# A change to a kernel

A Trainium2 kernel in Tile for eight cores. Each change is traced through the code before it is run; then its result is given, and at the end why.

## The inputs

From the reference program:

~~~python
D_MODEL = 1024
BATCH = 1
SEQ = 512
DEPTH = 2
HEAD_DIM = 64
ROPE_THETA = 10000.0
EPS = 1e-6
NEG = -1e30
D_FF = 4 * D_MODEL
N_MEM = 256
MEM_HEADS = 4
NSA_HEADS = 12
NSA_KV_HEADS = 3
NSA_GQA = NSA_HEADS // NSA_KV_HEADS
CMP_BLOCK = 32
CMP_STRIDE = 16
CMP_HIDDEN = 256
SEL_BLOCK = 64
SEL_TOPK = 16
WINDOW = 512
NSA_Q_BLOCK = 32
SEL_FORCE = 1e9
DIL_PATTERNS = ((128, 1), (512, 4), (2048, 16))
N_DIL_GROUPS = 3
DIL_SLOTS = 8
DIL_Q_BLOCK = 64
N_A_LAYERS = DEPTH // 2
N_B_LAYERS = DEPTH - N_A_LAYERS
MEM_W = MEM_HEADS * HEAD_DIM
A_Q = NSA_HEADS * HEAD_DIM
A_KV = NSA_KV_HEADS * HEAD_DIM
A_GATES = 3 * NSA_HEADS
A_IN = A_Q + 6 * A_KV + MEM_W + A_GATES
A_OUT = A_Q + MEM_W
A_SPLITS = (A_Q, A_Q + A_KV, A_Q + 2 * A_KV, A_Q + 3 * A_KV, A_Q + 4 * A_KV, A_Q + 5 * A_KV, A_Q + 6 * A_KV, A_Q + 6 * A_KV + MEM_W)
B_Q = N_DIL_GROUPS * DIL_SLOTS * HEAD_DIM
B_IN = B_Q + MEM_W
B_OUT = DIL_SLOTS * HEAD_DIM + MEM_W
SHARED_KV = 2 * DIL_SLOTS * HEAD_DIM
~~~

The reference program's inputs, by name, type and shape, before any split over the cores:

~~~text
x: bfloat16 [1, 512, 1024]
mem: bfloat16 [1, 256, 1024]
attn_norm: bfloat16 [2, 1024]
mlp_norm: bfloat16 [2, 1024]
w_up: bfloat16 [2, 1024, 4096]
w_down: bfloat16 [2, 4096, 1024]
mem_norm: bfloat16 [2, 1024]
w_mem_kv: bfloat16 [2, 1024, 512]
mem_q_norm: bfloat16 [2, 64]
mem_k_norm: bfloat16 [2, 64]
a_w_in: bfloat16 [1, 1024, 2212]
a_w_out: bfloat16 [1, 1024, 1024]
a_q_norm: bfloat16 [1, 64]
a_k_norm: bfloat16 [1, 3, 64]
a_cmp_pos: bfloat16 [1, 2, 32, 64]
a_cmp_w1: bfloat16 [1, 2, 2048, 256]
a_cmp_b1: bfloat16 [1, 2, 256]
a_cmp_w2: bfloat16 [1, 2, 256, 64]
a_cmp_b2: bfloat16 [1, 2, 64]
kv_norm: bfloat16 [1024]
w_kv_shared: bfloat16 [1024, 1024]
kv_k_norm: bfloat16 [64]
b_w_in: bfloat16 [1, 1024, 1792]
b_w_out: bfloat16 [1, 768, 1024]
b_q_norm: bfloat16 [1, 3, 64]
~~~

## The kernel

This version passes the check below. Parts that the changes do not touch are left out, as marked.

~~~python
import numpy as np
import concourse.bass as bass
from concourse import mybir
BF = mybir.dt.bfloat16
F32 = mybir.dt.float32
FR = mybir.dt.float32r
I32 = mybir.dt.int32
OP = mybir.AluOpType
AF = mybir.ActivationFunctionType
AX = mybir.AxisListType.X
AXES = ("core_a", "core_b", "hbm")
GROUPS = [list(range(8))]
NEG = -1e30
NEG2 = -(2.0 ** 100)
EPS = 1e-6
# ... lines 16 to 21 left out
def _tables():
# ... lines 23 to 37 left out
    kp16 = (8 * np.arange(16)[None, :] + rho[:, None]).reshape(-1)
    keyposA = (128 * np.arange(4)[:, None] + kp16[None, :]).reshape(-1)
    n = np.arange(32)
    cend = 16 * n + 31
    for c in range(8):
        t = np.concatenate([8 * j + rho[c], 8 * j + rho[c]])
        rope[c] = cs(t)
        maskt[c] = np.where(keyposA[None, :] <= t[:64, None], 0, NEG2).reshape(64, 4, 128)
        ok = (cend[None, :] <= t[:, None]) & (n < 31)[None, :]
        cmq[c] = np.where(ok, 0, NEG)
        for g in range(3):
            cmk[c, 32 * g:32 * g + 32, g] = np.where(ok[:64].T, 0, NEG)
        flag[c, :, 0] = t >= 31
        ropec[c] = cs(cend[(12 * c + np.arange(12)) % 32])
    s2, jj = np.divmod(np.arange(128), 64)
    bandq = np.zeros((128, 4, 512), np.float32)
    bandk = np.zeros((128, 4, 512), np.float32)
    tq = keypos
    for i in range(4):
        ti = 8 * jj + i + 4 * s2
        d = ti[:, None] - keypos[None, :]
        bandq[:, i] = np.where((d >= 0) & (d <= 128), 0, NEG)
        d = tq[None, :] - ti[:, None]
        bandk[:, i] = np.where((d >= 0) & (d <= 128), 0, NEG)
    t0 = 8 * jj + 4 * s2
    d = t0[:, None] - t0[None, :]
    m1 = np.where(d >= 0, 0, NEG)
    m2 = np.where((d >= 0) & (d % 16 == 0), 0, NEG)
    m12q = np.concatenate([m1, m2], 1)
    m12k = np.concatenate([m1.T, m2.T], 1)
    return dict(rope=rope, maskt=maskt, cmq=cmq, cmk=cmk, flag=flag, ropec=ropec,
                bandq=bandq, bandk=bandk, m12q=m12q, m12k=m12k)
def kernel(tc, ins, outs):
    nc = tc.nc
    from contextlib import ExitStack
    with ExitStack() as es:
        cst = es.enter_context(tc.sbuf_pool(name="cst", bufs=1))
        wk = es.enter_context(tc.sbuf_pool(name="wk", bufs=2))
        pp = es.enter_context(tc.psum_pool(name="pp", bufs=8))
        _body(tc, nc, ins, outs, cst, wk, pp)
def _body(tc, nc, ins, outs, cst, wk, pp):
    V, S, G, T, SP = nc.vector, nc.scalar, nc.gpsimd, nc.tensor, nc.sync
    dbg = globals().get("_dbg", lambda *a: None)
    out = outs[0]
    np_bf = mybir.dt.np(BF)
    tb = _tables()
    f32_tabs = ("rope", "flag", "ropec", "maskt")
    dram = {k: nc.inline_tensor(v.astype(np.float32 if k in f32_tabs else np_bf), name="tab_" + k) for k, v in tb.items()}
    ident_d = nc.inline_tensor(np.eye(128, dtype=np.float32).astype(np_bf), name="tab_ident")
    sel_d = nc.inline_tensor(np.tile(np.eye(12, dtype=np.float32), (8, 1)), name="tab_sel")
    oneh = np.zeros((128, 256), np.float32)
    oneh[0, :128] = 1
    oneh[1, 128:] = 1
    oneh_d = nc.inline_tensor(oneh.astype(np_bf), name="tab_oneh")
# ... lines 92 to 98 left out
    def ps(name="b", dt=F32, n=512):
        return pp.tile([128, n], dt, name=name, tag="b")
# ... lines 101 to 103 left out
    def bcl(ap, n):
        return ap.unsqueeze(2).to_broadcast([ap.shape[0], ap.shape[1], n])
    def bcast(dst, src, repeat=None, rearrange=None, sizes=None):
        with tc.collective(replica_groups=GROUPS, shared_outs=[dst], sems=1) as cc:
            (r,) = cc.sems
            inc = cc.remote_dma_broadcast_einops(dst, src, remote_sem=r, repeat=repeat, rearrange=rearrange, sizes=sizes)
            cc.wait_inc(r, inc, acquire=[dst])
# ... lines 111 to 118 left out
    def load(gate, out, in_, depth=3):
# ... lines 120 to 124 left out
        chain.append(d)
# ... lines 126 to 130 left out
    idb = cst.tile([128, 128], BF, name="idb")
    S.dma_start(out=idb[:], in_=ident_d[:, :])
# ... lines 133 to 135 left out
    S.dma_start(out=grow[0:16, :], in_=ins["attn_norm"][:, :].rearrange("l (k p) -> (l k) p", p=128))
    S.dma_start(out=grow[16:32, :], in_=ins["mlp_norm"][:, :].rearrange("l (k p) -> (l k) p", p=128))
    S.dma_start(out=grow[32:40, :], in_=ins["kv_norm"][:].rearrange("(k p) -> k p", p=128))
    S.dma_start(out=grow[40:56, :], in_=ins["mem_norm"][:, :].rearrange("l (k p) -> (l k) p", p=128))
# ... lines 140 to 150 left out
    for i, (nm, g) in enumerate(gains):
# ... lines 152 to 156 left out
    w1r = cst.tile([64, 2, 2, 2, 256], FR, name="w1r", tag="w1r")
# ... lines 158 to 164 left out
    wq = cst.tile([128, 8, 1060], BF, name="wq", tag="W2")
    for h in range(2):
        SP.dma_start(out=wq[:, 4 * h:4 * h + 4, 0:768], in_=awin[:, 4 * h:4 * h + 4, 0:768])
        SP.dma_start(out=wq[:, 4 * h:4 * h + 4, 768:1060], in_=awin[:, 4 * h:4 * h + 4, 1920:2212])
    memx = cst.tile([32, 1024], BF, name="memx", tag="xb")
    SP.dma_start(out=memx[:], in_=ins["mem"][0])
    sel96 = cst.tile([96, 12], FR, name="sel96")
    SP.dma_start(out=sel96[:].bitcast(F32), in_=sel_d[:, :])
    b1 = cst.tile([4, 128], BF, name="b1")
    SP.dma_start(out=b1[:], in_=ins["a_cmp_b1"][0].rearrange("i (h p) -> (i h) p", p=128))
# ... lines 175 to 183 left out
    KT = cst.tile([128, 24, 128], FR, name="KT", tag="KT")
    flag = cst.tile([128, 1], F32, name="flag")
    SP.dma_start(out=flag[:], in_=dyn(dram["flag"]))
    oneh = cst.tile([128, 256], BF, name="oneh")
    SP.dma_start(out=oneh[:], in_=oneh_d[:, :])
# ... lines 189 to 197 left out
    wmem = [cst.tile([128, 8, 512], BF, name=f"wmem{l}", tag=f"M{l}") for l in range(2)]
    def load_wmem(gate):
        for l in range(2):
            for h in range(2):
                load(gate, wmem[l][:, 4 * h:4 * h + 4], ins["w_mem_kv"][l].rearrange("(k p) n -> p k n", p=128)[:, 4 * h:4 * h + 4])
# ... lines 203 to 207 left out
    def load_mlp(l, gate):
        wup.append(cst.tile([128, 8, 512], BF, name=f"wup{l}", tag="M0"))
        wdn.append(cst.tile([128, 4, 1024], BF, name=f"wdn{l}", tag="M1"))
# ... lines 211 to 216 left out
    idr = cst.tile([128, 128], FR, name="idr")
    V.tensor_copy(idr[:], idb[:])
    onesb = cst.tile([128, 128], BF, name="onesb")
    V.memset(onesb[:], 1.0)
    hall = cst.tile([128, 3072], FR, name="hall", tag="PT")
    kc4 = hall[0:64, 0:768].rearrange("p (i a n) -> p i a n", i=2, a=4)
    hidp = hall[0:96, 768:1280]
    hidg = hall[0:96, 1280:1792]
    G.memset(hall[0:64, 0:768].bitcast(F32), 0.0)
    gps = ps("gps", BF)
    T.transpose(gps[:, 0:56], grow[:], idb[0:56, 0:56])
    gT = cst.tile([128, 56], F32, name="gT")
    V.tensor_copy(gT[:], gps[:, 0:56])
    def gcol(i):
        return gT[:, 8 * i:8 * i + 8]
# ... lines 232 to 236 left out
    def mk_tab(a, b, i, rp, p0, p1):
        G.tensor_tensor(out=a[p0:p1], in0=rp[p0:p1, 0:64], in1=gall[p0:p1, i, :], op=OP.mult)
        G.tensor_tensor(out=b[p0:p1, 0:32], in0=rp[p0:p1, 64:96], in1=gall[p0:p1, i, 32:64], op=OP.mult)
        G.tensor_tensor(out=b[p0:p1, 32:64], in0=rp[p0:p1, 96:128], in1=gall[p0:p1, i, 0:32], op=OP.mult)
# ... lines 241 to 251 left out
    for nm in ("mq0", "mq1"):
        t = cst.tile([128, 64], F32, name="g_" + nm)
        G.tensor_copy(t[:], gall[:, GV[nm], :])
        mqg.append(t)
    def rsqrt(v, p, n):
        t = wk.tile([128, n], I32, name=f"rq_t{n}")
        y = wk.tile([128, n], F32, name=f"rq_y{n}")
        a = wk.tile([128, n], F32, name=f"rq_a{n}")
        V.tensor_scalar(out=t[0:p], in0=v.bitcast(I32), scalar1=1, scalar2=None, op0=OP.logical_shift_right)
        V.tensor_scalar(out=y[0:p].bitcast(I32), in0=t[0:p], scalar1=-1, scalar2=0x5F3759DF, op0=OP.mult, op1=OP.add)
        for _ in range(2):
            V.scalar_tensor_tensor(out=a[0:p], in0=y[0:p], scalar=-0.5, in1=y[0:p], op0=OP.mult, op1=OP.mult)
            V.tensor_tensor(out=a[0:p], in0=a[0:p], in1=v, op=OP.mult)
            V.scalar_tensor_tensor(out=y[0:p], in0=a[0:p], scalar=1.5, in1=y[0:p], op0=OP.add, op1=OP.mult)
        return y
    def norm_rope(U, p, H, epsw, parts, groups=None):
        sq = wk.tile([128, 512], F32, name="n_sq", bufs=1)
        sqv = sq[0:p, 0:H * 64].rearrange("p (h d) -> p h d", d=64)
        S.activation(sqv, U, AF.Square)
        ss = wk.tile([128, 8], F32, name="n_ss")
        V.tensor_reduce(out=ss[0:p, 0:H], in_=sqv, axis=AX, op=OP.add)
        v = wk.tile([128, 8], F32, name="n_v")
        V.tensor_scalar(out=v[0:p, 0:H], in0=ss[0:p, 0:H], scalar1=1.0 / 64, scalar2=epsw, op0=OP.mult, op1=OP.add)
        ri = rsqrt(v[0:p, 0:H], p, H)
        t1 = wk.tile([128, 512], F32, name="n_t1")
        t1v = t1[0:p, 0:H * 64].rearrange("p (h d) -> p h d", d=64)
        t2 = wk.tile([128, 512], F32, name="n_t2", bufs=1)
        t2v = t2[0:p, 0:H * 64].rearrange("p (h d) -> p h d", d=64)
        for h0, h1, ta, tbb, out in parts:
            n = h1 - h0
            V.tensor_tensor(out=t1v[:, h0:h1], in0=U[:, h0:h1], in1=bc(ta, n), op=OP.mult)
            if tbb is not None:
                V.tensor_tensor(out=t2v[:, h0:h1, 0:32], in0=U[:, h0:h1, 32:64], in1=bc(tbb[:, 0:32], n), op=OP.mult)
                V.tensor_tensor(out=t2v[:, h0:h1, 32:64], in0=U[:, h0:h1, 0:32], in1=bc(tbb[:, 32:64], n), op=OP.mult)
                V.tensor_tensor(out=t1v[:, h0:h1], in0=t1v[:, h0:h1], in1=t2v[:, h0:h1], op=OP.add)
        for h0, h1, ta, tbb, out in parts:
            for a, b in (groups or [(h0, h1)]):
                if a >= h0 and b <= h1:
                    V.tensor_tensor(out=out[:, a - h0:b - h0], in0=t1v[:, a:b], in1=bcl(ri[0:p, a:b], 64), op=OP.mult)
    def hilo_k(hi, lo, src, gi, ks):
        for k in ks:
            g = gT[:, 8 * gi + k:8 * gi + k + 1]
            S.activation(hi[:, k, :], src[:, k, :], AF.Copy, scale=g)
            V.scalar_tensor_tensor(out=lo[:, k, :], in0=src[:, k, :], scalar=g, in1=hi[:, k, :], op0=OP.mult, op1=OP.subtract)
    def hilo(src, gi, nm, p=128, n=64, ks=range(8)):
        hi = wk.tile([128, 8, n], BF, name=f"hi_{nm}", bufs=1)
        lo = wk.tile([128, 8, n], BF, name=f"lo_{nm}", bufs=1)
        hilo_k(hi, lo, src, gi, ks)
        return hi, lo
    xps = ps("xps", BF, 1024)
    for k in range(8):
        T.transpose(xps[:, 64 * k:64 * k + 64], x2[0:64, 128 * k:128 * k + 128], idb[0:64, 0:64])
    xpv = xps[:, 0:512].rearrange("p (k n) -> p k n", k=8)
    hi, lo = hilo(xpv, 0, "a")
    xT = cst.tile([128, 8, 64], F32, name="xT0", tag="xa")
    S.copy(xT[:], xpv)
    junk = wk.tile([128, 1024], BF, name="junk", tag="yb")
    ssx = cst.tile([128, 1], F32, name="ssx")
    S.activation(junk[:], x2[:], AF.Square, accum_out=ssx[:])
    wx = cst.tile([128, 1], F32, name="wx")
    V.tensor_scalar(out=wx[:], in0=ssx[:], scalar1=1.0 / 1024, scalar2=EPS, op0=OP.mult, op1=OP.add)
    epsw = cst.tile([128, 1], F32, name="epsw")
    V.tensor_scalar(out=epsw[:], in0=wx[:], scalar1=EPS, scalar2=None, op0=OP.mult)
    rx = rsqrt(wx[:], 128, 1)
    rxa = cst.tile([128, 1], F32, name="rxa")
# ... lines 317 to 322 stand in the diff
        for t, hl in enumerate((hi, lo)):
            st, sp = (k == 0 and t == 0), (k == 7 and t == 1)
            for b in range(2):
                T.matmul(pk[64 * b:64 * b + 64, 0:384], lhsT=hl[:, k, :], rhs=wkv[:, k, 384 + 384 * b:768 + 384 * b], start=st, stop=sp)
            for b in range(2):
                T.matmul(pc[64 * b:64 * b + 64, 0:192], lhsT=hl[:, k, :], rhs=wkv[:, k, 192 * b:192 * b + 192], start=st, stop=sp)
    w2r = cst.tile([128, 2, 2, 64], FR, name="w2r")
    G.tensor_copy(w2r[:], w2[:])
    cps = ps("cps", BF)
    T.transpose(cps[0:64, 0:8], pos[:], idb[0:8, 0:8])
    posT = cst.tile([64, 8], F32, name="posT")
    V.tensor_copy(posT[:], cps[0:64, 0:8])
    kvc = cst.tile([128, 3, 64], FR, name="kvc")
    S.activation(kvc[:], pc[:, 0:192].rearrange("p (g d) -> p g d", d=64), AF.Copy, scale=rxa[:])
    cps2 = ps("cps2")
    for g in range(3):
        T.matmul(cps2[0:64, 128 * g:128 * g + 128], lhsT=kvc[:, g, :], rhs=idr[:], start=True, stop=True)
    kcv = cps2[0:64, 0:384].rearrange("p (g i j) -> p g i j", g=3, i=2)
    kc4v = kc4.rearrange("p i a (g n) -> p i a g n", g=3)
    for i in range(2):
        for ha in range(4):
            o, x_, sc = kc4v[:, i, ha, :, 0:31], kcv[:, :, i, ha:ha + 61:2], posT[:, 4 * i + ha:4 * i + ha + 1]
            if ha < 2:
                V.tensor_scalar(out=o, in0=x_, scalar1=sc, scalar2=None, op0=OP.add)
            else:
                S.activation(o, x_, AF.Identity, bias=sc)
    hp_ = ps("hps")
    for i in range(2):
        for ha in range(4):
            T.matmul(hp_[0:96, 256 * i:256 * i + 256], lhsT=kc4[:, i, ha, :], rhs=w1r[:, i, ha // 2, ha % 2, :], start=(ha == 0), stop=(ha == 3))
    S.copy(hidp[:, 0:256], hp_[0:96, 0:256])
    V.tensor_copy(hidp[:, 256:512], hp_[0:96, 256:512])
    bcast(hidg, hidp, rearrange="R (S c) f -> S (R c) f", sizes={"c": 12})
    vb = cst.tile([128, 3, 66], FR, name="vb")
    V.memset(vb[:].bitcast(F32), 1.0)
    S.activation(vb[:, :, 0:64], pk[:, 192:384].rearrange("p (g d) -> p g d", d=64), AF.Copy, scale=rxa[:])
# ... lines 359 to 364 stand in the diff
    kTs = cst.tile([64, 384], FR, name="kTs")
    S.copy(kTs[:], kps[0:64, 0:384])
# ... lines 367 to 408 stand in the diff
              groups=[(0, 2), (2, 6), (6, 8)])
# ... lines 410 to 426 stand in the diff
    V.tensor_scalar(out=gate[:, :, 0], in0=gate[:, :, 0], scalar1=flag[:], scalar2=None, op0=OP.mult)
    dbg("gate", gate[:], [128, 6, 3])
    def mem_scores(l, qTm):
        mx = wk.tile([128, 2], F32, name="mmx")
        for hp in range(2):
            s_ = ps("ms")
            for hh in range(2):
                T.matmul(s_[:, 256 * hh:256 * hh + 256], lhsT=qTm[:, hp, :], rhs=KMv[:, 2 * hp + hh, l].rearrange("p k n -> p (k n)"), start=True, stop=True)
            for hh in range(2):
                V.tensor_reduce(out=mx[64 * hh:64 * hh + 64, hp:hp + 1], in_=s_[64 * hh:64 * hh + 64, 256 * hh:256 * hh + 256], axis=AX, op=OP.max)
        ng = wk.tile([128, 2], BF, name="mng")
        V.tensor_scalar(out=ng[:], in0=mx[:], scalar1=-1.0, scalar2=None, op0=OP.mult)
        return ng
    def mem_exp(l, qTm, ng):
        nps = ps("mnp", BF)
        for hp in range(2):
            T.transpose(nps[0:1, 128 * hp:128 * hp + 128], ng[:, hp:hp + 1], idb[:])
        V.tensor_copy(mnT[0:1, :], nps[0:1, 0:256])
        st = ps("mst")
        pT = wk.tile([128, 2, 4, 64], FR, name="mpT", bufs=1)
        for mk in range(2):
            T.matmul(st[:, 256 * mk:256 * mk + 256], lhsT=oneh[:, 0:128], rhs=mnT[:], start=True, stop=False, skip_group_check=True)
            for h in range(4):
                T.matmul(st[:, 256 * mk + 64 * h:256 * mk + 64 * h + 64], lhsT=KMv[:, h, l, mk, :],
                         rhs=qTm[:, h // 2, 64 * (h % 2):64 * (h % 2) + 64], start=False, stop=(h == 3), skip_group_check=True)
        S.activation(pT[:], st[:].rearrange("p (k h j) -> p k h j", k=2, h=4), AF.Exp, scale=0.125)
        return pT
    def mem_pv(l, pT, odst):
# ... lines 455 to 461 left out
        for hh in range(2):
            sl = slice(64 * hh, 64 * hh + 64)
            V.reciprocal(rd[sl], omv[sl, :, hh, 64])
            V.tensor_tensor(out=odst[sl], in0=omv[sl, :, hh, 0:64], in1=bcl(rd[sl], 64), op=OP.mult)
    o_a = cst.tile([128, 8, 64], F32, name="o_a", tag="x2")
    KTv = KT[:].rearrange("p (g b k) n -> p g b k n", g=3, b=2)
    Vgv = Vg[:].rearrange("p (b k) (g d) -> p b k g d", b=2, g=3)
    qTv = qT[:].rearrange("p a (h j) -> p (a h) j", h=2)
# ... lines 470 to 494 left out
    osb, ngs = {}, {}
    BP = {}
    def att_scores(g):
        mx = wk.tile([128, 2, 2], F32, name="amx", bufs=3)
        for hp in range(2):
            for b in range(2):
                s_ = ps("as")
                mm = T.matmul(s_[:], lhsT=qT[:, 2 * g + hp, :], rhs=KTv[:, g, b].rearrange("p k n -> p (k n)"), start=True, stop=True)
                V.tensor_reduce(out=mx[:, hp, b:b + 1], in_=s_[:], axis=AX, op=OP.max)
        ng = wk.tile([128, 2, 2], BF, name="ang", bufs=3)
# ... lines 505 to 531 stand in the diff
                T.matmul(ot[0:66, 256 * b:256 * b + 256].rearrange("p (h j) -> p h j", h=4)[:, :, 16 * kt:64], lhsT=Vgv[:, b, kt, g, :],
# ... lines 533 to 538 stand in the diff
        cf = wk.tile([128, 2, 2], F32, name="acf")
        V.reciprocal(cf[:], obv[:, :, :, 64])
        V.tensor_tensor(out=cf[:], in0=cf[:], in1=gate[:, 2 * g:2 * g + 2, 1:3], op=OP.mult)
        oo = wk.tile([128, 2, 2, 64], F32, name="aoo", bufs=3)
        for hp in range(2):
# ... lines 544 to 566 stand in the diff
        cs = ps("cs")
        csv = cs[:, 0:192].rearrange("p (h n) -> p h n", n=32)
        T.matmul(csv, lhsT=idb[:], rhs=bc(cmq[:], 6), start=True, stop=False, skip_group_check=True)
        for h in range(6):
            T.matmul(csv[:, h, :], lhsT=qT[0:64, h, :], rhs=KCv[:, 32 * (h // 2):32 * (h // 2) + 32], start=False, stop=(h == 5), skip_group_check=True)
        cmx = wk.tile([128, 6], F32, name="cmx")
        V.tensor_reduce(out=cmx[:], in_=csv, axis=AX, op=OP.max)
        V.tensor_scalar(out=cmx[:], in0=cmx[:], scalar1=-1e28, scalar2=None, op0=OP.max)
        cse = wk.tile([128, 6, 32], F32, name="cse", bufs=1)
        V.tensor_tensor(out=cse[:], in0=csv, in1=bcl(cmx[:], 32), op=OP.subtract)
# ... lines 577 to 588 stand in the diff
            T.matmul(oc[:, 198 * hp:198 * hp + 198], lhsT=PC[:, 128 * hp:128 * hp + 128], rhs=VCb[:].rearrange("p g d -> p (g d)"), start=True, stop=True)
        cf = wk.tile([128, 3, 2], F32, name="ccf")
        V.tensor_scalar(out=cf[:], in0=ocv[:, :, :, 64], scalar1=1e-30, scalar2=None, op0=OP.max)
        V.reciprocal(cf[:], cf[:])
        V.tensor_tensor(out=cf[:], in0=cf[:], in1=gate[:, :, 0].rearrange("p (g h) -> p g h", h=2), op=OP.mult)
        oct_ = wk.tile([128, 6, 64], F32, name="oct", tag="xg", bufs=1)
        V.tensor_tensor(out=oct_[:].rearrange("p (g h) d -> p g h d", h=2), in0=ocv[:, :, :, 0:64],
                        in1=cf[:].unsqueeze(3).to_broadcast([128, 3, 2, 64]), op=OP.mult)
        return oct_
    yps = [ps(f"yp{h}")[:].rearrange("p (k t n) -> p k t n", k=4, t=2) for h in range(2)]
    oTa = cst.tile([128, 4, 2, 2, 64], BF, name="oTa")
    ohi = wk.tile([128, 8, 64], BF, name="ohi", tag="hi_k", bufs=1)
    olo = wk.tile([128, 8, 64], BF, name="olo", tag="lo_k", bufs=1)
    order = []
    def outproj(c):
        sl = slice(2 * c, 2 * c + 2)
        if c < 3:
            V.tensor_tensor(out=o_a[:, sl, :], in0=osb[c][:, :, 0, :], in1=oct_[:, sl, :], op=OP.add)
        S.copy(ohi[:, sl, :], o_a[:, sl, :])
        V.tensor_tensor(out=olo[:, sl, :], in0=o_a[:, sl, :], in1=ohi[:, sl, :], op=OP.subtract)
        op_ = ps("otp", BF)
        for t, src in enumerate((ohi, olo)):
            T.transpose(op_[:, 128 * t:128 * t + 128], src[:, sl, :].rearrange("p h d -> p (h d)"), idb[:])
        S.copy(oTa[:, c].rearrange("p h t j -> p t h j"), op_[:, 0:256].rearrange("p (t h j) -> p t h j", t=2, h=2))
        order.append(c)
        for d in range(8):
# ... lines 615 to 626 stand in the diff
            T.matmul(kcp[0:12, 64 * i:64 * i + 64], lhsT=hg_[:, 2 * i + ht, :], rhs=w2r[:, i, ht, :], start=(ht == 0), stop=(ht == 1))
    kcb = wk.tile([12, 2, 64], F32, name="kcb")
    V.tensor_tensor(out=kcb[:], in0=kcp[0:12, 0:128].rearrange("p (i d) -> p i d", d=64), in1=b2[:], op=OP.add)
    vcb = cst.tile([12, 66], FR, name="vcb")
    V.memset(vcb[:].bitcast(F32), 1.0)
    V.tensor_copy(vcb[:, 0:64], kcb[:, 1, :])
    eps12 = cst.tile([12, 1], F32, name="eps12")
# ... lines 634 to 640 stand in the diff
    S.activation(vm[64:128, :, 0:64], pmv[64:128], AF.Copy, scale=rm[64:128])
    mkr = wk.tile([64, 4, 64], FR, name="mkr", bufs=1)
    norm_rope(pmv[0:64], 64, 4, epm[0:64], [(0, 4, mkg[:], None, mkr[:])])
    mkt = ps("mkt")
    for h in range(4):
        T.matmul(mkt[0:64, 64 * h:64 * h + 64], lhsT=mkr[:, h, :], rhs=idr[0:64, 0:64], start=True, stop=True)
    mks = cst.tile([64, 256], FR, name="mks")
    V.tensor_copy(mks[:], mkt[0:64, 0:256])
    KM = cst.tile([128, 16, 128], FR, name="KM")
    G.memset(KM[64:128].bitcast(F32), 0.0)
    VM = cst.tile([128, 4, 264], FR, name="VM")
    bcasts([(KM[0:64].rearrange("p a (r q) -> p a r q", q=16), mks[:], dict(repeat="R p (a q) -> S p a R q", sizes={"q": 16})),
# ... lines 653 to 659 stand in the diff
    V.tensor_copy(kcs[:], kct[0:64, 0:12])
    KC = cst.tile([64, 8, 12], FR, name="KC")
    VC = cst.tile([96, 66], FR, name="VC")
    VCb = cst.tile([96, 3, 66], FR, name="VCb")
    G.memset(VCb[:].bitcast(F32), 0.0)
    bcasts([(KC[:], kcs[:], dict(repeat="R p f -> S p R f")),
            (VC[:], vcb[:], dict(repeat="R p f -> S (R p) f"))])
    for g in range(3):
        G.tensor_copy(VCb[32 * g:32 * g + 32, g, :], VC[32 * g:32 * g + 32, :])
# ... lines 669 to 688 stand in the diff
            V.tensor_tensor(out=xA[:, 4 * half:4 * half + 4, :], in0=yps[half][:, :, t, :],
                            in1=(xT, xA)[t][:, 4 * half:4 * half + 4, :], op=OP.add)
    dbg("xA", xA[:], [128, 8, 64])
    bq2 = cst.tile([128, 8, 768], BF, name="bq2", tag="KT")
    BP["bq2"] = bq2
    load_b3(None)
    btab = []
    for nm in ("bq0", "bq1", "bq2", "kk"):
        a, b, _ = rope_tab(nm, rope)
        mk_tab(a, b, GV[nm], rope, 0, 128)
        btab.append((a, b))
    wbh = cst.tile([128, 4, 1024], BF, name="wbh", tag="wo")
    wbm = cst.tile([128, 2, 1024], BF, name="wbm", tag="qT")
# ... lines 702 to 708 left out
    def stats(xt, nm):
        sq = wk.tile([128, 8, 64], BF, name="st_sq", bufs=1)
        S.activation(sq[:], xt[:], AF.Square)
        return sq
    def mlp(l, xt, last, done=None, after=None):
        hgs = []
        big = cst.tile([128, 3, 2048], BF, name="hgb", tag="PT")
        for h in range(2):
            hb = wk.tile([128, 4, 64], BF, name="hb")
            V.tensor_tensor(out=hb[:], in0=xt[:, 4 * h:4 * h + 4, :], in1=bcl(gcol(2 + l)[:, 4 * h:4 * h + 4], 64), op=OP.mult)
            hg = big[:, h, :].rearrange("p (r n) -> p r n", r=8)
            bcast(hg, hb[:].rearrange("p k n -> p (k n)"), repeat="R p f -> S p R f")
            hgs.append(hg.rearrange("p r (k n) -> p r k n", k=4))
        sq = stats(xt, "m")
        sp_ = ps("sp")
        for k in range(8):
            T.matmul(sp_[:, 0:64], lhsT=onesb[:], rhs=sq[:, k, :], start=(k == 0), stop=(k == 7))
        r2 = wk.tile([128, 64], F32, name="r2", bufs=1)
        V.tensor_scalar(out=r2[:], in0=sp_[:, 0:64], scalar1=1.0 / 1024, scalar2=EPS, op0=OP.mult, op1=OP.add)
        V.reciprocal(r2[:], r2[:])
        ups = [ps(f"up{f}") for f in range(4)]
        for h in range(2):
            for f in range(4):
                for k in range(4):
                    mm = T.matmul(ups[f][:].rearrange("p (r n) -> p r n", n=64), lhsT=wup[l][:, 4 * h + k, 128 * f:128 * f + 128],
                             rhs=hgs[h][:, :, k, :], start=(h == 0 and k == 0), stop=(h == 1 and k == 3))
        hid = big[:, 2, :].rearrange("p (f n) -> p f n", f=4)
        for f in range(4):
            ra = wk.tile([128, 512], BF, name="ra", tag="ajk")
            S.activation(ra[:], ups[f][:], AF.Relu)
            V.tensor_tensor(out=hid[:, f, :], in0=ra[:], in1=ra[:], op=OP.mult)
        xn = cst.tile([128, 8, 64], BF if last else F32, name=f"xn{l}", tag="xa")
        rcs = {}
        def down(p):
            yb = wk.tile([128, 8, 2, 64], BF, name="yb")
            for dl in range(2):
# ... lines 745 to 748 left out
                (S.copy if dl == 0 else V.tensor_copy)(yb[:, :, dl, :], dps[:].rearrange("p (r n) -> p r n", n=64))
            rc = wk.tile([128, 8, 128], BF, name="rc")
            bcast(rc[:], yb[:].rearrange("p s d n -> p s (d n)"), rearrange="R p S f -> S p R f")
            rcs[p] = rc
        def total(p):
            sm = ps("sm")
            for r in range(8):
                mm = T.matmul(sm[:, 0:128], lhsT=idb[:], rhs=rcs[p][:, r, :], start=(r == 0), stop=(r == 7))
            t = wk.tile([128, 2, 64], F32, name="mt")
            V.tensor_tensor(out=t[:], in0=sm[:, 0:128].rearrange("p (k n) -> p k n", k=2), in1=bc(r2[:], 2), op=OP.mult)
            V.tensor_tensor(out=xn[:, 2 * p:2 * p + 2, :], in0=t[:], in1=xt[:, 2 * p:2 * p + 2, :], op=OP.add)
            if done is not None:
                done(p, xn)
            return mm
# ... lines 763 to 776 left out
    hkh, hkl = hilo(None, 4, "k", ks=())
    hah, hal = hilo(None, 1, "a", ks=())
    sq2 = wk.tile([128, 8, 2, 64], BF, name="sq2", tag="mpT", bufs=1)
# ... lines 780 to 782 left out
    def bproj_prep(p, xn):
        ks = (2 * p, 2 * p + 1)
        hilo_k(hkh, hkl, xn, 4, ks)
        hilo_k(hah, hal, xn, 1, ks)
        sl = slice(2 * p, 2 * p + 2)
        S.activation(sq2[:, sl], xn[:, sl, :].unsqueeze(2).to_broadcast([128, 2, 2, 64]), AF.Square)
    def bproj(p):
# ... lines 790 to 793 left out
        ks = (2 * p, 2 * p + 1)
        for k in ks:
            for t, hl in enumerate((hkh, hkl)):
                for b in range(2):
                    T.matmul(pkb[64 * b:64 * b + 64, 0:256], lhsT=hl[:, k, :], rhs=bkw[:, k, :, b, :], start=(k == 0 and t == 0), stop=(k == 7 and t == 1), skip_group_check=True)
            T.matmul(pkb[:, 256:258], lhsT=sq2[:, k].rearrange("p t n -> p (t n)"), rhs=onesb[:, 0:2], start=False, stop=(k == 7), skip_group_check=True)
        for k in ks:
            for t, hl in enumerate((hah, hal)):
                for b in range(2):
                    T.matmul(pq01[64 * b:64 * b + 64, :], lhsT=hl[:, k, :], rhs=w01[:, k, :, b, :], start=(k == 0 and t == 0), stop=(k == 7 and t == 1))
        for k in ks:
            for t, hl in enumerate((hah, hal)):
                for b in range(2):
                    T.matmul(pq2[64 * b:64 * b + 64, 0:384], lhsT=hl[:, k, :], rhs=w2_[:, k, :, b, :], start=(k == 0 and t == 0), stop=(k == 7 and t == 1))
        for k in ks:
# ... lines 809 to 814 left out
    V.tensor_scalar(out=wxb[:], in0=sqp[:, 0:1], scalar1=1.0 / 1024, scalar2=EPS, op0=OP.mult, op1=OP.add)
    epb = wk.tile([128, 1], F32, name="epb")
    V.tensor_scalar(out=epb[:], in0=wxb[:], scalar1=EPS, scalar2=None, op0=OP.mult)
    rb = rsqrt(wxb[:], 128, 1)
    vbs = wk.tile([64, 8, 64], BF, name="vbs", tag="hi_k", bufs=1)
    S.activation(vbs[:].rearrange("p h d -> p (h d)"), pvb[0:64, :], AF.Copy, scale=rb[0:64])
# ... lines 821 to 824 left out
    S.copy(VB[0:64, :, 0:64], VT[:, 0:8:2, :])
    S.copy(VB[64:128, :, 0:64], VT[:, 1:8:2, :])
    qk_s = cst.tile([64, 8, 4, 64], FR, name="qk_s", tag="W1")
    qTm = cst.tile([128, 2, 128], FR, name="qTm")
    G.memset(qTm[64:128].bitcast(F32), 0.0)
    def send_T(src, x, eng):
        t = ps("bqt")
        for hp in range(4):
            T.matmul(t[0:64, 128 * hp:128 * hp + 128], lhsT=src[:, hp, :], rhs=idr[:], start=True, stop=True)
        eng(qk_s[:, :, x, :], t[0:64, :].rearrange("p (s j) -> p s j", j=64))
    krb = wk.tile([128, 4, 64], FR, name="krb", bufs=1)
    norm_rope(pkb[:, 0:256].rearrange("p (h d) -> p h d", d=64), 128, 4, epb[:], [(0, 4, btab[3][0][:], btab[3][1][:], krb[:])])
    send_T(krb, 3, S.copy)
    qr0 = wk.tile([128, 4, 64], FR, name="qrb")
    qr1 = wk.tile([128, 4, 64], FR, name="qrb")
# ... lines 840 to 842 left out
    send_T(qr1, 1, S.copy)
    qr = wk.tile([128, 4, 64], FR, name="qrb")
    qmb = wk.tile([128, 2, 64], FR, name="qmb", bufs=1)
# ... lines 846 to 848 left out
    QK = cst.tile([128, 4, 8, 64], FR, name="QK", tag="PT")
# ... lines 850 to 853 left out
    for hp in range(2):
        T.matmul(t[0:64, 128 * hp:128 * hp + 128], lhsT=qmb[:, hp, :], rhs=idr[:], start=True, stop=True)
    S.copy(qTm[0:64].rearrange("p h j -> p (h j)"), t[0:64, 0:256])
    omb = wk.tile([128, 2, 64], BF, name="omb", bufs=1)
    mem_pv(1, mem_exp(1, qTm[:], mem_scores(1, qTm[:])), omb[:])
    omp = ps("omp", BF)
    T.transpose(omp[:, 0:128], omb[:].rearrange("p h d -> p (h d)"), idb[:])
    omT = wk.tile([128, 2, 64], BF, name="omT", bufs=1)
    S.copy(omT[:].rearrange("p h j -> p (h j)"), omp[:, 0:128])
    bmx = wk.tile([128, 4], F32, name="bmx", bufs=1)
    bng = wk.tile([128, 4], BF, name="bng", bufs=1)
    bnp = ps("bnp", BF)
    for i in range(4):
        s_ = ps("bs")
        mm = T.matmul(s_[:], lhsT=QKf[:, 0, 128 * i:128 * i + 128], rhs=QKf[:, 3, :], start=True, stop=True)
        if i == 0:
            load_wb(mm)
            load_mlp(1, mm)
# ... lines 872 to 876 left out
        V.tensor_tensor_reduce(out=jk[:, 0:256], in0=s2[:, 0:256], in1=m12q[:], scale=1.0, scalar=NEG, op0=OP.add, op1=OP.max, accum_out=mt[:])
        jk = wk.tile([128, 512], BF, name="ajk")
        V.tensor_tensor_reduce(out=jk[:], in0=s_[:], in1=bandq[:, i, :], scale=1.0, scalar=mt[:], op0=OP.add, op1=OP.max, accum_out=bmx[:, i:i + 1])
        V.tensor_scalar(out=bng[:, i:i + 1], in0=bmx[:, i:i + 1], scalar1=-1.0, scalar2=None, op0=OP.mult)
        T.transpose(bnp[0:1, 128 * i:128 * i + 128], bng[:, i:i + 1], idb[:])
# ... lines 882 to 886 left out
    for i in range(4):
        st = ps("bst")
        T.matmul(st[:], lhsT=QKf[:, 3, 128 * i:128 * i + 128], rhs=QKf[:, 0, :], start=True, stop=False)
        T.matmul(st[:], lhsT=oneh[:, 0:128], rhs=bnT[:, 0:512], start=False, stop=False)
        T.matmul(st[:], lhsT=idb[:], rhs=bandk[:, i, :], start=False, stop=True)
        S.activation(PB[:, i, :], st[:], AF.Exp, scale=0.125)
        s2 = ps("bst2")
        T.matmul(s2[:, 0:256], lhsT=idb[:], rhs=m12k[:], start=True, stop=False, skip_group_check=True)
        for x in range(2):
            o_ = s2[:, 128 * x:128 * x + 128]
            T.matmul(o_, lhsT=oneh[:, 0:128], rhs=bnT[:, 128 * i:128 * i + 128], start=False, stop=False, skip_group_check=True)
            T.matmul(o_, lhsT=QKf[:, 3, 128 * i:128 * i + 128], rhs=QKf[:, 1 + x, 128 * i:128 * i + 128], start=False, stop=(x == 1), skip_group_check=True)
        S.activation(P12[:, i, :], s2[:, 0:256], AF.Exp, scale=0.125)
    ob = ps("bob")
    obv = ob[:, 0:264].rearrange("p (i d) -> p i d", d=66)
    for i in range(4):
        for k in range(4):
            T.matmul(obv[:, i, :], lhsT=PB[:, k, 128 * i:128 * i + 128], rhs=VB[:, k, :], start=(k == 0), stop=False)
        for x in range(2):
            T.matmul(obv[:, i, :], lhsT=P12[:, i, 128 * x:128 * x + 128], rhs=VB[:, i, :], start=False, stop=(x == 1))
    rdb = wk.tile([128, 4], F32, name="rdb", bufs=1)
    V.reciprocal(rdb[:], obv[:, :, 64])
    on = wk.tile([128, 4, 64], BF, name="on", bufs=1)
    V.tensor_tensor(out=on[:], in0=obv[:, :, 0:64], in1=bcl(rdb[:], 64), op=OP.mult)
    otp = ps("otpb", BF)
    for i in range(4):
        T.transpose(otp[0:64, 128 * i:128 * i + 128], on[:, i, :], idb[:])
    oTs = cst.tile([64, 8, 64], BF, name="oTs")
    S.copy(oTs[:].rearrange("p s j -> p (s j)"), otp[0:64, 0:512])
# ... lines 916 to 918 left out
    for d in range(8):
        for hh in range(2):
            T.matmul(yp[:, 64 * d:64 * d + 64], lhsT=wbm[:, hh, 128 * d:128 * d + 128], rhs=omT[:, hh, :], start=(d == 0 and hh == 0), stop=False, skip_group_check=True)
    for d in range(8):
        for h in range(4):
            T.matmul(yp[:, 64 * d:64 * d + 64], lhsT=wbh[:, h, 128 * d:128 * d + 128], rhs=oTr[:, h, :], start=False, stop=(h == 3), skip_group_check=True)
    xC = cst.tile([128, 8, 64], F32, name="xC", tag="xb")
    V.tensor_tensor(out=xC[:], in0=yp[:].rearrange("p (k n) -> p k n", k=8), in1=xB[:], op=OP.add)
# ... lines 927 to 929 left out
    def finish(p, xD):
        tp = ps("ftp", BF)
        for dl in range(2):
            T.transpose(tp[0:64, 128 * dl:128 * dl + 128], xD[:, 2 * p + dl, :], idb[:])
        ob_ = wk.tile([64, 256], BF, name="fob")
        S.copy(ob_[:], tp[0:64, 0:256])
# ... lines 936 to 940 left out
~~~

## The check

Each version is built for the chip and then run in the instruction-level simulator with its race detector on. The run must end, and the outputs must be finite and agree with the reference within bounds. A version can fail by a data race, a semaphore race, a deadlock, NaN or inf, wrong values, a read of memory that it has not written, or a refusal by the build. The simulator fills memory that was never written with NaN and refuses most reads of bytes that still belong to an earlier tile. Tile gives a tile its slot at its first write; tiles of one tag take their slots in the order in which the code first writes them, while other ready work may be reordered; a deadlock over slots is found when the kernel is built. The race detector takes semaphore waits and drains, with what follows from them, as order. Queue order serves between TensorE's matmuls and transposes, except in the row-tile case below; on another engine it does not order a compute instruction's write after an earlier compute instruction's read, whatever the distance. It also counts as data races, when nothing orders them, two engines on one PSUM bank and 32-partition quadrant, reads included; two matmuls from different row tiles of one tiling mode into one bank and quadrant; and two Pool instructions in which different Q7 cores both read or both write the same 16 partitions, the cores being counted from each operand's start partition. A wait on an engine's compute instruction covers its earlier compute instructions. Most reads of SBUF or PSUM bytes last written under another tensor's name are refused, padding included.

## Change 1, to the kernel above

~~~diff
--- before.py
+++ after.py
@@ -317,6 +317,8 @@
     V.tensor_copy(rxa[:], rx[:])
     rxh = cst.tile([128, 1], F32, name="rxh")
     V.tensor_scalar(out=rxh[:], in0=rx[:], scalar1=0.5, scalar2=None, op0=OP.mult)
+    man = tc.manual_schedule(engines={mybir.EngineType.PE})
+    man.__enter__()
     pk = ps("pk")
     pc = ps("pc")
     for k in range(8):
@@ -359,6 +361,18 @@
     Vg = cst.tile([128, 8, 198], FR, name="Vg", tag="Vg")
     krp = cst.tile([128, 3, 64], FR, name="krp")
     norm_rope(pk[:, 0:192].rearrange("p (g d) -> p g d", d=64), 128, 3, epsw[:], [(0, 3, kta[:], ktb[:], krp[:])])
+    pq = ps("pq")
+    pg = ps("pg")
+    wqv = wq[:, :, 0:1024].rearrange("p k (h t d) -> p k h t d", t=2, d=64)
+    wgv = wq[:, :, 1024:1060].rearrange("p k (h t d) -> p k h t d", t=2, d=3)
+    def pq_mm(ks):
+        for k in ks:
+            for t, hl in enumerate((hi, lo)):
+                st, sp = (k == 0 and t == 0), (k == 7 and t == 1)
+                for b in range(2):
+                    mm = T.matmul(pq[64 * b:64 * b + 64, :], lhsT=hl[:, k, :], rhs=wqv[:, k, :, b, :], start=st, stop=sp)
+        return mm
+    pq_mm(range(0, 4))
     kps = ps("kps")
     for g in range(3):
         T.matmul(kps[0:64, 128 * g:128 * g + 128], lhsT=krp[:, g, :], rhs=idr[:], start=True, stop=True)
@@ -367,42 +381,28 @@
     bcasts([(KT[0:64].rearrange("p a (r q) -> p a r q", q=16), kTs[:], dict(repeat="R p (a q) -> S p a R q", sizes={"q": 16})),
             (Vg[:], vb[:].rearrange("p g d -> p (g d)"), dict(repeat="R (b p) f -> S (R p) b f", sizes={"p": 16}))])
     dbg("Vg", Vg[:], [128, 8, 198])
-    mps = ps("mps", BF)
-    for k in range(8):
-        T.transpose(mps[:, 32 * k:32 * k + 32], memx[:, 128 * k:128 * k + 128], idb[0:32, 0:32])
-    mpv = mps[:, 0:256].rearrange("p (k n) -> p k n", k=8)
-    mhl = [hilo(mpv, 5 + l, f"m{l}", n=32) for l in range(2)]
-    mj = wk.tile([32, 1024], BF, name="mj", tag="yb")
-    ssm = wk.tile([128, 1], F32, name="ssm")
-    S.activation(mj[:], memx[:], AF.Square, accum_out=ssm[0:32])
-    for b in range(1, 4):
-        V.tensor_copy(ssm[32 * b:32 * b + 32], ssm[0:32])
-    wm = wk.tile([128, 1], F32, name="wm")
-    V.tensor_scalar(out=wm[:], in0=ssm[:], scalar1=1.0 / 1024, scalar2=EPS, op0=OP.mult, op1=OP.add)
-    epm = wk.tile([128, 1], F32, name="epm")
-    V.tensor_scalar(out=epm[:], in0=wm[:], scalar1=EPS, scalar2=None, op0=OP.mult)
-    rm = rsqrt(wm[:], 128, 1)
-    pq = ps("pq")
-    pg = ps("pg")
-    wqv = wq[:, :, 0:1024].rearrange("p k (h t d) -> p k h t d", t=2, d=64)
-    wgv = wq[:, :, 1024:1060].rearrange("p k (h t d) -> p k h t d", t=2, d=3)
-    for k in range(8):
-        for t, hl in enumerate((hi, lo)):
-            st, sp = (k == 0 and t == 0), (k == 7 and t == 1)
-            for b in range(2):
-                T.matmul(pq[64 * b:64 * b + 64, :], lhsT=hl[:, k, :], rhs=wqv[:, k, :, b, :], start=st, stop=sp)
+    gate_q = pq_mm(range(4, 8))
     for k in range(8):
         for b in range(2):
             T.matmul(pg[64 * b:64 * b + 64, 0:18], lhsT=hi[:, k, :], rhs=wgv[:, k, :, b, :], start=(k == 0), stop=(k == 7))
-    load_wmem(None)
-    pm = ps("pm")
-    for k in range(8):
-        for t in range(2):
-            for kv in range(2):
-                for l in range(2):
-                    o = 64 * kv + 32 * l
-                    T.matmul(pm[o:o + 32, 0:256], lhsT=mhl[l][t][:, k, :], rhs=wmem[l][:, k, 256 * kv:256 * kv + 256],
-                             start=(k == 0 and t == 0), stop=(k == 7 and t == 1), tile_position=(0, o))
+    load_wmem(gate_q)
+    hs = ps("hs")
+    for q in range(4):
+        T.matmul(hs[:, 12 * q:12 * q + 12], lhsT=hidg[:, 128 * q:128 * q + 128], rhs=sel96[:], start=True, stop=True)
+    bps = ps("bps", BF)
+    T.transpose(bps[:, 0:4], b1[:], idb[0:4, 0:4])
+    b1T = cst.tile([128, 4], F32, name="b1T")
+    V.tensor_copy(b1T[:], bps[:, 0:4])
+    hx = wk.tile([128, 4, 12], F32, name="hx")
+    V.tensor_tensor(out=hx[:], in0=hs[:, 0:48].rearrange("p (i c) -> p i c", c=12), in1=bcl(b1T[:], 12), op=OP.add)
+    h2 = wk.tile([128, 4, 12], F32, name="h2")
+    V.tensor_tensor(out=h2[:], in0=hx[:], in1=hx[:], op=OP.mult)
+    V.tensor_scalar(out=h2[:], in0=h2[:], scalar1=0.044715, scalar2=1.0, op0=OP.mult, op1=OP.add)
+    V.tensor_tensor(out=h2[:], in0=h2[:], in1=hx[:], op=OP.mult)
+    S.activation(h2[:], h2[:], AF.Tanh, scale=float(np.sqrt(2 / np.pi)))
+    V.tensor_scalar(out=h2[:], in0=h2[:], scalar1=0.5, scalar2=0.5, op0=OP.mult, op1=OP.add)
+    hg_ = wk.tile([128, 4, 12], FR, name="hg_")
+    V.tensor_tensor(out=hg_[:], in0=h2[:], in1=hx[:], op=OP.mult)
     pqv = pq[:].rearrange("p (h d) -> p h d", d=64)
     qrp = cst.tile([128, 8, 64], FR, name="qrp")
     norm_rope(pqv, 128, 8, epsw[:], [(0, 6, qta[:], qtb[:], qrp[:, 0:6, :]), (6, 8, mqg[0][:], None, qrp[:, 6:8, :])],
@@ -410,17 +410,12 @@
     qT = cst.tile([128, 8, 128], FR, name="qT")
     G.memset(qT[64:128, 6:8, :].bitcast(F32), 0.0)
     S.copy(qT[64:128, 0:6, :].rearrange("p a (h j) -> p (a h) j", h=2), bc(idb[64:128, 64:128], 12))
-    def q_transposes(src, dst, n0, n1, eng):
-        for a, m in ((0, 2), (2, 4), (6, 2)):
-            t = ps("qps")
-            for h in range(m):
-                T.matmul(t[0:64, 128 * h:128 * h + 128], lhsT=src[:, a + h, :], rhs=idr[:], start=True, stop=True)
-            o = dst[0:64, a:a + m, :].rearrange("p h n -> p (h n)")
-            if a != 2:
-                S.copy(o, t[0:64, 0:128 * m])
-            else:
-                V.tensor_copy(o, t[0:64, 0:128 * m])
-    q_transposes(qrp, qT, 0, 8, None)
+    def q_tr(i):
+        a, m = ((0, 2), (2, 4), (6, 2))[i]
+        t = ps("qps")
+        for h in range(m):
+            T.matmul(t[0:64, 128 * h:128 * h + 128], lhsT=qrp[:, a + h, :], rhs=idr[:], start=True, stop=True)
+        S.copy(qT[0:64, a:a + m, :].rearrange("p h n -> p (h n)"), t[0:64, 0:128 * m])
     gate = cst.tile([128, 6, 3], F32, name="gate")
     S.activation(gate[:], pg[:, 0:18].rearrange("p (h t) -> p h t", t=3), AF.Tanh, scale=rxh[:])
     V.tensor_scalar(out=gate[:], in0=gate[:], scalar1=0.5, scalar2=0.5, op0=OP.mult, op1=OP.add)
@@ -505,27 +500,29 @@
         V.tensor_scalar(out=ng[:], in0=mx[:], scalar1=-1.0, scalar2=None, op0=OP.mult)
         ngs[g] = ng
         return mm
-    def att_exp(g):
+    def att_T(g):
         nps = ps("anp", BF)
         for hp in range(2):
             T.transpose(nps[0:2, 128 * hp:128 * hp + 128], ngs[g][:, hp, :], idb[:])
         V.tensor_copy(nTall[0:2, 256 * g:256 * g + 256], nps[0:2, 0:256])
+    def att_ST(g):
         nT = nTall[:, 256 * g:256 * g + 256].rearrange("p (h j) -> p h j", h=4)
         for b in range(2):
             pt = PT[2 * g + b]
+            o3 = {}
             for kts in ((0, 1), (2, 3)):
                 st = ps("ast")
                 off = 0
                 for kt in kts:
                     w = 64 - 16 * kt
-                    o3 = st[:, off:off + 4 * w].rearrange("p (h j) -> p h j", h=4)
-                    T.matmul(o3, lhsT=KTv[:, g, b, kt, :], rhs=qTv[:, 4 * g:4 * g + 4, 16 * kt:64], start=True, stop=False, skip_group_check=True)
-                    T.matmul(o3, lhsT=oneh[:, 128 * b:128 * b + 128], rhs=nT[:, :, 16 * kt:64], start=False, stop=True, skip_group_check=True)
-                    S.activation(pt[:, kt, :, 16 * kt:64], o3, AF.Exp, scale=0.125)
+                    o3[kt] = st[:, off:off + 4 * w].rearrange("p (h j) -> p h j", h=4)
                     off += 4 * w
+            for kt in range(4):
+                T.matmul(o3[kt], lhsT=KTv[:, g, b, kt, :], rhs=qTv[:, 4 * g:4 * g + 4, 16 * kt:64], start=True, stop=False, skip_group_check=True)
+                T.matmul(o3[kt], lhsT=oneh[:, 128 * b:128 * b + 128], rhs=nT[:, :, 16 * kt:64], start=False, stop=True, skip_group_check=True)
+                S.activation(pt[:, kt, :, 16 * kt:64], o3[kt], AF.Exp, scale=0.125)
+    ats_, obv_ = {}, {}
     def att_pv(g):
-        ob = ps("aob")
-        obv = ob[:, 0:264].rearrange("p (h b d) -> p h b d", h=2, b=2)
         ot = ps("aot")
         for b in range(2):
             for kt in range(4):
@@ -533,6 +530,11 @@
                          rhs=PT[2 * g + b][:, kt, :, 16 * kt:64], start=(kt == 0), stop=(kt == 3), skip_group_check=True)
         ats = wk.tile([66, 512], FR, name="ats", tag="n_t1")
         S.copy(ats[:], ot[0:66, :])
+        ats_[g] = ats
+    def att_B(g):
+        ats = ats_[g]
+        ob = ps("aob")
+        obv = ob[:, 0:264].rearrange("p (h b d) -> p h b d", h=2, b=2)
         for hp in range(2):
             for b in range(2):
                 T.matmul(obv[:, hp, b, :], lhsT=ats[:, 256 * b + 128 * hp:256 * b + 128 * hp + 128], rhs=idr[0:66, 0:66], start=True, stop=True)
@@ -544,23 +546,6 @@
             V.tensor_tensor(out=oo[:, hp], in0=obv[:, hp, :, 0:64], in1=bcl(cf[:, hp, :], 64), op=OP.mult)
         V.tensor_tensor(out=oo[:, :, 0, :], in0=oo[:, :, 0, :], in1=oo[:, :, 1, :], op=OP.add)
         osb[g] = oo
-    hs = ps("hs")
-    for q in range(4):
-        T.matmul(hs[:, 12 * q:12 * q + 12], lhsT=hidg[:, 128 * q:128 * q + 128], rhs=sel96[:], start=True, stop=True)
-    bps = ps("bps", BF)
-    T.transpose(bps[:, 0:4], b1[:], idb[0:4, 0:4])
-    b1T = cst.tile([128, 4], F32, name="b1T")
-    V.tensor_copy(b1T[:], bps[:, 0:4])
-    hx = wk.tile([128, 4, 12], F32, name="hx")
-    V.tensor_tensor(out=hx[:], in0=hs[:, 0:48].rearrange("p (i c) -> p i c", c=12), in1=bcl(b1T[:], 12), op=OP.add)
-    h2 = wk.tile([128, 4, 12], F32, name="h2")
-    V.tensor_tensor(out=h2[:], in0=hx[:], in1=hx[:], op=OP.mult)
-    V.tensor_scalar(out=h2[:], in0=h2[:], scalar1=0.044715, scalar2=1.0, op0=OP.mult, op1=OP.add)
-    V.tensor_tensor(out=h2[:], in0=h2[:], in1=hx[:], op=OP.mult)
-    S.activation(h2[:], h2[:], AF.Tanh, scale=float(np.sqrt(2 / np.pi)))
-    V.tensor_scalar(out=h2[:], in0=h2[:], scalar1=0.5, scalar2=0.5, op0=OP.mult, op1=OP.add)
-    hg_ = wk.tile([128, 4, 12], FR, name="hg_")
-    V.tensor_tensor(out=hg_[:], in0=h2[:], in1=hx[:], op=OP.mult)
     PTt = cst.tile([128, 3, 4, 4, 64], FR, name="PTt", tag="PT")
     PT = [PTt[:, i % 3] for i in range(6)]
     def cmp_scores():
@@ -577,12 +562,14 @@
         pcm = wk.tile([128, 2, 3, 32], FR, name="pcm", bufs=1)
         S.activation(pcm[:].rearrange("p h g n -> p g h n"), cse[:].rearrange("p (g h) n -> p g h n", h=2), AF.Exp, scale=0.125)
         return pcm
-    def cmp_pv(pcm):
+    def cmp_T(pcm):
         ct = ps("ct")
         for hp in range(2):
             T.matmul(ct[0:96, 128 * hp:128 * hp + 128], lhsT=pcm[:, hp].rearrange("p g n -> p (g n)"), rhs=idr[:], start=True, stop=True)
         PC = wk.tile([96, 256], FR, name="PC", bufs=1)
         S.copy(PC[:], ct[0:96, 0:256])
+        return PC
+    def cmp_pv(PC):
         oc = ps("oc")
         ocv = oc[:, 0:396].rearrange("p (h g d) -> p g h d", h=2, g=3)
         for hp in range(2):
@@ -615,12 +602,46 @@
             for hh in range(2):
                 T.matmul(yps[d // 4][:, d % 4], lhsT=wo[:, 2 * c + hh, 128 * d:128 * d + 128], rhs=oTa[:, c, hh],
                          start=(len(order) == 1 and hh == 0 and d % 4 == 0), stop=(len(order) == 4 and hh == 1), skip_group_check=True)
+    q_tr(0)
     gate0 = att_scores(0)
     load_wo(gate0)
     load_mlp(0, gate0)
     load_b(gate0)
     load_b2(gate0)
+    q_tr(1)
     att_scores(1)
+    q_tr(2)
+    mps = ps("mps", BF)
+    for k in range(8):
+        T.transpose(mps[:, 32 * k:32 * k + 32], memx[:, 128 * k:128 * k + 128], idb[0:32, 0:32])
+    mpv = mps[:, 0:256].rearrange("p (k n) -> p k n", k=8)
+    mhl = []
+    for l in range(2):
+        xg = wk.tile([128, 8, 32], F32, name="xgm", tag="xg", bufs=1)
+        mh = wk.tile([128, 8, 32], BF, name=f"hi_m{l}", bufs=1)
+        ml = wk.tile([128, 8, 32], BF, name=f"lo_m{l}", bufs=1)
+        V.tensor_tensor(out=xg[:], in0=mpv, in1=bcl(gcol(5 + l), 32), op=OP.mult)
+        S.copy(mh[:], xg[:])
+        V.tensor_tensor(out=ml[:], in0=xg[:], in1=mh[:], op=OP.subtract)
+        mhl.append((mh, ml))
+    mj = wk.tile([32, 1024], BF, name="mj", tag="yb")
+    ssm = wk.tile([128, 1], F32, name="ssm")
+    S.activation(mj[:], memx[:], AF.Square, accum_out=ssm[0:32])
+    for b in range(1, 4):
+        V.tensor_copy(ssm[32 * b:32 * b + 32], ssm[0:32])
+    wm = wk.tile([128, 1], F32, name="wm")
+    V.tensor_scalar(out=wm[:], in0=ssm[:], scalar1=1.0 / 1024, scalar2=EPS, op0=OP.mult, op1=OP.add)
+    epm = wk.tile([128, 1], F32, name="epm")
+    V.tensor_scalar(out=epm[:], in0=wm[:], scalar1=EPS, scalar2=None, op0=OP.mult)
+    rm = rsqrt(wm[:], 128, 1)
+    pm = ps("pm")
+    for k in range(8):
+        for t in range(2):
+            for kv in range(2):
+                for l in range(2):
+                    o = 64 * kv + 32 * l
+                    T.matmul(pm[o:o + 32, 0:256], lhsT=mhl[l][t][:, k, :], rhs=wmem[l][:, k, 256 * kv:256 * kv + 256],
+                             start=(k == 0 and t == 0), stop=(k == 7 and t == 1), tile_position=(0, o))
     kcp = ps("kcp")
     for i in range(2):
         for ht in range(2):
@@ -634,7 +655,9 @@
     V.memset(eps12[:], EPS)
     kcr = wk.tile([12, 1, 64], FR, name="kcr")
     norm_rope(kcb[:, 0:1, :], 12, 1, eps12[:], [(0, 1, cta[0:12], ctb[0:12], kcr[:])])
-    att_exp(0)
+    att_T(0)
+    att_ST(0)
+    att_scores(2)
     pmv = pm[:, 0:256].rearrange("p (h d) -> p h d", d=64)
     vm = cst.tile([128, 4, 66], FR, name="vm")
     V.memset(vm[64:128].bitcast(F32), 1.0)
@@ -653,7 +676,6 @@
             (VM[:], vm[64:128].rearrange("p h d -> p (h d)"), dict(repeat="R (b p) f -> S (R p) b f", sizes={"p": 16}))])
     KMv = KM[:].rearrange("p (h l k) n -> p h l k n", h=4, l=2)
     VMv = VM[:].rearrange("p (l k) (h d) -> p l k h d", l=2, d=66)
-    att_scores(2)
     kct = ps("kct")
     T.matmul(kct[0:64, 0:12], lhsT=kcr[:, 0, :], rhs=idr[0:12, 0:12], start=True, stop=True)
     kcs = cst.tile([64, 12], FR, name="kcs")
@@ -669,20 +691,27 @@
     KCv = KC[:].rearrange("p r c -> p (r c)")
     dbg("KC", KC[:], [64, 8, 12])
     dbg("VC", VC[:], [96, 66])
+    att_T(1)
     att_pv(0)
-    att_exp(1)
+    att_ST(1)
+    att_B(0)
+    att_T(2)
+    att_pv(1)
+    att_ST(2)
+    att_B(1)
     pcm = cmp_scores()
+    att_pv(2)
     ms = mem_scores(0, qT[:, 6:8, :])
-    att_pv(1)
+    att_B(2)
+    cpt = cmp_T(pcm)
     mp = mem_exp(0, qT[:, 6:8, :], ms)
-    oct_ = cmp_pv(pcm)
+    oct_ = cmp_pv(cpt)
+    outproj(0)
     mem_pv(0, mp, o_a[:, 6:8, :])
-    att_exp(2)
-    outproj(0)
-    outproj(3)
-    att_pv(2)
     outproj(1)
     outproj(2)
+    outproj(3)
+    man.__exit__(None, None, None)
     xA = cst.tile([128, 8, 64], F32, name="xA", tag="xb")
     for half in range(2):
         for t in range(2):
~~~

### Trace

**Step 1. Hunks in order.**
- H1: opens `tc.manual_schedule` on PE before `pk`/`pc`, so TensorE follows code order.
- H2: adds `pq`, `pg`, `wqv`, `wgv` and `pq_mm`, and runs k 0..3 into `pq` before `kps`.
- H3: removes the `mps`, `mhl`, `ssm`, `rm` and `pm` blocks here. `pq_mm(4..8)` yields `gate_q`, and `load_wmem(gate_q)` replaces `load_wmem(None)`. The `hs`/`bps`/`hx`/`h2`/`hg_` block moves up.
- H4: `q_transposes` becomes `q_tr(i)`, not called yet.
- H5: `att_exp` splits into `att_T` and `att_ST`, with dict `o3`.
- H6: `att_pv` keeps `aot` and `ats` (tag `n_t1`); `att_B` takes `aob`.
- H7: old `hs` block removed.
- H8: `cmp_pv` splits into `cmp_T` and `cmp_pv(PC)`.
- H9: `q_tr` calls sit among the scores. The memory block now follows `load_mlp`, using tag `xg`, `hi_m{l}` and `lo_m{l}`.
- H10, H11: `att_scores(2)` moves up.
- H12: new attention order, `outproj` 0,1,2,3, then the manual region closes.

**Step 2. `pq` split (H2, H3).** `st` is true only at k=0, t=0 and `sp` only at k=7, t=1. The first call runs k=0..3 (16 matmuls), the second k=4..7 (16). Between them PE writes only `kps`, another tile of tag `b`. Could the `start=True` matmuls of `kps` clear the bits of `pq`? The Trainium skill's PSUM page limits the clear to the output's own bank and quadrants, and PSUM tiles are padded to a bank each, so `pq` keeps its sum. The two b halves write partitions 0-63 and 64-127 with K=128, which makes them column tiles. `hi` and `lo` were written by `hilo(xpv, 0, "a")`, and their tags return only at `hilo(None, 1, "a")`, far below.

**Step 3. The moved `hs` block.** `hidg` is `hall[0:96, 1280:1792]`, tag `PT`, filled by the `bcast` above. `PTt` has the same tag. Its first write is the `S.activation(pt[...])` in `att_ST(0)`, after the `hs` matmuls in code, so it waits for the release of `hall`. `sel96`, `b1` and `idb` are loaded at the top. `hg_` lives to `kcp` without another tile of its name. `PT` is bound before `att_ST` is called.

**Step 4. `qT` coverage.** `q_tr(0)` writes columns 0:2, `q_tr(1)` 2:6, `q_tr(2)` 6:8, on partitions 0-63. `att_scores(0)` reads 0:2 after `q_tr(0)`. `att_scores(1)` reads 2:4 and `att_scores(2)` 4:6, both after `q_tr(1)`. `mem_scores` reads 6:8 and comes last. Partitions 64-127 are filled by the memset (6:8) and the copy (0:6). The widest transpose takes m=4, so 512 fp32 or one bank. Every read follows its write in code.

**Step 5. Memory block.** `xg = mpv * bcl(gcol(5+l), 32)` has one PSUM input and one SBUF input, which is legal for VectorE. `gcol(5+l)` is `gT[:, 8*(5+l):...]`, the same gains as `hilo(..., 5 + l, ...)`. `mh` is the bf16 rounding and `ml` the remainder, so the sum is the same value. Tag `xg`, one slot: l=0, then l=1, then `oct_` (1536 B against 1024 B). Each earlier holder ends at its subtraction. `rm` sits in an `rq_y1` tile with two slots: `rx` is already copied out, `rm` is the second, and the `kcr` norm (H=1) takes the slot of `rx`. No third one comes before `vm` and `mkr` are done.

**Step 6. `wmem` against `wup`.** `wmem[0]` and `wup[0]` share tag `M0`, `wmem[1]` and `wdn[0]` share `M1`, in a pool with one buffer. `load_mlp(0, gate0)` now precedes the `pm` matmuls that read `wmem`. Are the bytes overwritten, or does a cycle form? A release depends on all accessors of the tile, the `pm` matmuls among them, so the `wup` DMA cannot get the slot before they finish. That excludes the overwrite. For a cycle, `pm` would have to wait on something behind the `wup` load. `pm` needs `mhl` (from `memx`, loaded directly) and the `wmem` loads, which stand earlier in the chain and are gated by `gate_q`, a matmul before `pm`. `load_wo` also precedes `load_mlp`; loads behind it (`load_b`, `load_b2`) are presumably for the later layer. The body of `load` and part of `load_mlp` are left out. On the printed lines the effect is a late MLP weight load, and late loads behind it in the chain, since `tc.manual_schedule` holds only PE to code order and other engines' work that does not depend on a blocked DMA may move past it.

**Step 7. PE order against PSUM slots.** Eight slots, and with PE in order no evacuation may need a later matmul beyond the window. `hx` reads `hs` and needs `b1T` from `bps`, the next tile: two live. `pk` needs only `rxa`, the rope tables and `epsw`. `pg` ends at `gate`, which needs `rxh`. `as` tiles end at a reduction. `pm` ends at `vm` and `mkr`, needing `rm` and `epm`. `att_ST` holds two `ast` tiles per b. `yps` take their two slots at `outproj(0)`, not at `ps()`. From there `om`, `otp` and the two `yps` make few live tiles. No count reaches eight with a consumer waiting on a later matmul.

**Step 8. `PT` and `ats` rotation.** Indices are `(2g+b) % 3`. ST(0) writes 0,1 and pv(0) reads them. ST(1), after pv(0), writes 2,0. pv(1) reads 2,0, then ST(2) writes 1,2 and pv(2) reads 1,2. Each overwrite follows its reader. `ats` uses two `n_t1` slots: pv(0), B(0), pv(1), B(1), pv(2), B(2), so at most one is live. The last two norms with that tag before `ats` 0 (`kcr`, `mkr`) precede it in code and need only `kcp` and `pm`, earlier on PE.

**Step 9. `att_ST` banks.** kt 0 and 1 take 256+192=448 columns, kt 2 and 3 take 128+64=192. kt=0 finishes both its matmuls before the `start` of kt=1 clears the bits, and clearing leaves data intact. The activation on `o3[0]` and the matmul into `o3[1]` share a bank; same-bank accesses of two engines within a tile are serialized.

**Step 10. Late order.** `cmp_scores` needs `KC`, from `kct`, `kcr`, `kcp`, `hg_`, all earlier on PE. `mem_scores` needs `KM` from `mkt`, also earlier. `cmp_T` writes `PC` before `cmp_pv(cpt)` reads it. `outproj(0)` has `osb[0]` and `oct_`; `outproj(3)` follows `mem_pv`. `order` has length 1 at c=0, so `start` falls there at d%4==0, and length 4 at c=3, which gives `stop`.

**Step 11. Weighing.** No step found a fault. The riskiest access is the `wup`/`wdn` load on the slots of `wmem` before `pm` in code. It is closed by the release depending on every reader, and by `pm` depending only on loads ahead of it. What remains is the unseen chain in `load` and how in-order PE meets the slots, where a failure would be a deadlock at build. The forecast is a pass.

Verdict before the run: it passes the check (chance of passing: 77 in 100).

### Result

The version passed the check.

## Why change 1 passed

A near version produced NaN or inf:

~~~text
concourse.bass_interp.WorkerFailure: Worker process crashed during simulation: 1 (exit code 1), 2 (exit code 1), 3 (exit code 1), 4 (exit code 1), 5 (exit code 1), 6 (exit code 1), 7 (exit code 1), 8 (exit code 1)
Worker 1 raised bass_rust.NonfiniteError: dt.float32@ast_750_set:[[512, 128], [1, 256]]_acted has 2377 nonfinite elements, 7.2540283203125%
(The other workers' errors are in this exception's `raised`, and on stderr.)
~~~

From that version to this one:

~~~diff
--- before.py
+++ after.py
@@ -519,7 +519,6 @@
                     off += 4 * w
             for kt in range(4):
-                T.matmul(o3[kt], lhsT=oneh[:, 128 * b:128 * b + 128], rhs=nT[:, :, 16 * kt:64], start=True, stop=False, skip_group_check=True)
-            for kt in range(4):
-                T.matmul(o3[kt], lhsT=KTv[:, g, b, kt, :], rhs=qTv[:, 4 * g:4 * g + 4, 16 * kt:64], start=False, stop=True, skip_group_check=True)
+                T.matmul(o3[kt], lhsT=KTv[:, g, b, kt, :], rhs=qTv[:, 4 * g:4 * g + 4, 16 * kt:64], start=True, stop=False, skip_group_check=True)
+                T.matmul(o3[kt], lhsT=oneh[:, 128 * b:128 * b + 128], rhs=nT[:, :, 16 * kt:64], start=False, stop=True, skip_group_check=True)
                 S.activation(pt[:, kt, :, 16 * kt:64], o3[kt], AF.Exp, scale=0.125)
     ats_, obv_ = {}, {}
~~~

The easiest place to break was `att_ST`. One `ast` bank holds two score groups: kt 0 and 1 fill 256 + 192 = 448 columns, kt 2 and 3 fill 128 + 64 = 192. The deciding rule is in the Trainium skill's PSUM page: a `start=True` matmul clears the has_written bits of the whole bank in the quadrants it writes, not the data, and a later matmul without it overwrites where the bit is clear.

In this version the `KTv` matmul (`start=True`) and the `oneh`/`nT` matmul (`stop=True`) of one kt stand together in the loop. When kt=1 starts, kt=0 is already complete, so only bits are lost.

The near version issued all four `oneh`/`nT` matmuls with `start=True` first. The start of kt=1 cleared the bits of kt=0, and that of kt=3 those of kt=2. The `KTv` matmul with `start=False` then overwrote the negated maximum in kt=0 and kt=2 instead of adding to it, and `AF.Exp` with `scale=0.125` took unshifted scores.

The message fits: a read of an `ast` tile over `[1, 256]` columns on 128 partitions is exactly the width of kt=0, and 2377 of 32768 elements is 7.254 percent. That these are overflows of the exponential is likely; the message says only nonfinite.

On a chip. No chip run of this version is shown, and a pass in the simulator leaves that open.

The trace in hindsight. The forecast was right. Step 9 decided it: it names the shared bank, the 448 and 192 columns, and that "kt=0 finishes both its matmuls before the `start` of kt=1 clears the bits". Step 11 ranked the `wup`/`wdn` load as the riskiest access instead. Step 5 is false in "No third one comes before `vm` and `mkr` are done": after `rx` and `rm` the `kcr` norm is itself the third `rq_y1` tile and stands before both; it is a fourth that does not come. Its slot conclusion holds. Step 6 rested on the left-out body of `load` and on "presumably"; step 7 gave "No count reaches eight" without a full count. The pass settles both doubts for the build and the simulator.

To carry over. When matmuls of several accumulation groups in one PSUM bank and quadrant are regrouped, check that each group has issued its last matmul before the next group's `start=True`.
